# A change to a kernel

A Trainium2 kernel in raw Bass. Each change is traced through the code before it is run; then its result is given, and at the end why.

## The inputs

From the reference program:

~~~python
D_MODEL = 1024
BATCH = 1
SEQ = 512
DEPTH = 2
HEAD_DIM = 64
GROUP_HEADS = 4
GROUP_WIDTH = GROUP_HEADS * HEAD_DIM
N_GROUPS = 4
D_MIX = N_GROUPS * GROUP_WIDTH
NSA_HEADS = GROUP_HEADS
GDN_HEADS = GROUP_HEADS
MLSTM_HEADS = GROUP_HEADS
CMP_STRIDE = 16
CMP_BLOCK = 2 * CMP_STRIDE
CMP_HIDDEN = 256
SLC_BLOCK = 64
N_SLC = 16
N_LOCAL_SLC = 2
WINDOW = 512
Q_BLOCK = 128
FORCE = 1e6
N_BUCKETS = 32
MAX_DISTANCE = 128
SC_WIDTH = 3
GDN_CONV = 4
GDN_CHUNK = 64
MLSTM_CHUNK = 64
D_FF = 2816
N_SUBLAYERS = 3
EPS = 1e-6
D_IN = sum(s for _, s in IN_LAYOUT)
D_MIX_2 = D_MODEL
D_SGU = D_MIX_2 // 2
SGU_GROUPS = 4
SGU_GROUP_DIM = D_SGU // SGU_GROUPS
CHUNK = 128
D_ATTN = D_MIX_2 - D_SGU
N_HEADS = 4
HEAD_DIM_2 = D_ATTN // N_HEADS // 2
V_HEAD_DIM = 2 * HEAD_DIM_2
ROT_DIM = HEAD_DIM_2 // 4
ROPE_THETA = 500000.0
CONV_WIDTH = 3
D_IN_2 = 2 * D_SGU + 3 * D_ATTN
_first_inputs = second_inputs
_narrow_inputs = second_inputs
_drawn_inputs = setup_inputs
def setup_inputs(seed=0):
    out = dict(first_inputs(seed))
    for name, value in second_inputs(seed + 1).items():
        if name != "x":
            out[name + "_2"] = value
    return out
def setup_inputs(seed=0):
    import zlib
    import numpy as np
    out = dict(_drawn_inputs(seed))
    spreads = {}
    factors = {'q_norm_g': 8.0,
     'k_norm_g': 8.0,
     'gdn_norm_g': 8.0,
     'mlstm_norm_g': 8.0,
     'mix_norm_g': 2.828,
     'lambda_q1_2': 4.917,
     'lambda_k1_2': 3.483}
    for name, (base, spread) in spreads.items():
        noise = np.random.default_rng([zlib.crc32(name.encode()), seed]).standard_normal(out[name].shape)
        drawn = base * np.exp(spread * noise) if base else spread * noise
        out[name] = jnp.asarray(drawn.astype(out[name].dtype))
    for name, factor in factors.items():
        out[name] = (out[name] * factor).astype(out[name].dtype)
    return out
~~~

## The kernel

This version passes the check below. Parts that the changes do not touch are left out, as marked.

~~~python
from contextlib import ExitStack
import numpy as np
import concourse.bass as bass
from concourse import mybir
F32 = mybir.dt.float32
F32R = mybir.dt.float32r
I32 = mybir.dt.int32
ALU = mybir.AluOpType
ACT = mybir.ActivationFunctionType
AX = mybir.AxisListType
P = 128
T = 512
TT = T // P
# ... lines 14 to 88 left out
H = 4
# ... lines 90 to 129 left out
    at = {}
# ... lines 131 to 199 left out
    at = {}
# ... lines 201 to 214 left out
    for h, (p, q) in enumerate(((7, 0), (10, 0), (13, 0), (16, 1))):
        put(p, q, "values", h)
    for n in range(19):
        p, q = divmod(34 + 5 * n // 2, 4)
        put(p, q, "attend", n)
    for h, t in enumerate((((13, 2), (13, 3), (14, 1), (14, 2)), ((16, 0), (16, 1), (16, 3), (17, 1)),
                           ((18, 1), (18, 3), (19, 1), (19, 2)))):
        for name, (p, q) in zip(("y_reduce", "y_scale", "y_turn", "y_out"), t):
            put(p, q, name, h)
    for h, (p, q) in enumerate(((15, 0), (17, 3), (19, 2))):
        put(p, q, "y_split", h)
    put(19, 1, "out_third")
    put(19, 1, "gelu_u")
    put(19, 3, "u_mul")
    put(19, 3, "u_split")
    return at
PLACE2 = places2()
X_ID, X_ONE, X_BO, X_CM, X_CMT, X_SA, X_CS, X_SG, X_EPS = 0, P, 2 * P, 3 * P, 4 * P, 5 * P, 5 * P + 4, 5 * P + 32, 5 * P + 33
X_E64 = X_EPS + 1
X_MS = X_E64 + 1
X_TRI = X_MS + NCOL
X_ROT = X_TRI + P
X_IF = X_ROT + P
X_I2 = X_IF + 1
X_END = X_I2 + 32
WARM = 4
W2 = T // 2
HALVES = (slice(0, W2), slice(W2, T))
MS_BANK = (6, 5)
LAST_BANK = ((0, 1), (4, 5), (6, 7), (2, 3))
SUMS = slice(3 * P, 3 * P + TT)
ADA_PARTS = ((0, 4), (4, 8), (8, 14), (14, 16))
FIRST_COUNTS = {"w_in0": 704, "w_in1": 704, "w_hi": 88, "w_lo": 88, "w_used": 88, "sil": 4, "g_mul": 4, "g_hi": 44,
    "g_lo": 44, "x_new": 24, "x_mid": 16, "ada_in0": 480, "ada_in1": 480, "ada_in2": 96, "ada_in3": 96, "ada_sum": 72,
    "ada_done": 36, "mod_set": 10, "pool": 31, "sumsq": 3, "ms": 6, "ln": 19, "rstd": 6, "last_sq": 6, "hf": 48,
    "h_hi": 48, "h_lo": 48, "mixc_in0": 16, "mixc_in1": 16, "mixc_in2": 16, "mixc_in3": 16, "pm": 30, "cv": 24,
# ... lines 251 to 257 stand in the diff
    "a_v6": 1, "a_yc": 4, "a_exp": 4, "a_cmp": 9, "a_cv": 8,
    "a_s": 32, "a_l": 32, "a_nm": 8, "a_e": 32, "a_t": 32,
    "a_tc": 32, "a_pv": 32, "a_yv": 20, "y_hi": 8, "y_lo": 8, "x_half": 3, "half_ps": 3, "x_part": 8, "c_zero": 4, "o_used": 6, "sq0": 7,
    "r_in0": 352, "r_in1": 288, "q_sum": 80, "q_hi": 140, "q_lo": 140,
    "q_p": 200, "q_c": 20, "q_v": 160, "q_s": 60, "t_s": 8, "t_hi": 8, "t_lo": 8, "t_d": 2}
SECOND_COUNTS = {"w_in0": 704, "w_in1": 704, "w_hi": 88, "w_lo": 88, "w_used": 88, "sil": 22, "g_mul": 22, "g_hi": 22,
    "g_lo": 22, "x_new": 16, "ada_in0": 16, "ada_in1": 16, "mod_set": 1, "pool": 26, "sumsq": 2, "ms": 4,
    "ln": 12, "rstd": 4, "last_sq": 4, "hf": 32, "h_hi": 32, "h_lo": 32, "pm": 20, "conv_silu": 8, "b_pool": 1,
    "b_cv": 3, "b_ss": 1, "b_rs": 1, "n_sq": 4, "n_ss": 4, "n_rs": 4, "n_out": 4, "d_vt": 4, "d_vd": 4,
    "o_sq": 4, "o_v": 12, "o_rs": 4, "o_t": 4, "c_kt": 8, "c_v1": 8, "c_vt": 4, "c_a": 4, "c_v2": 8, "c_qd": 8,
    "c_z": 44, "c_xu": 88, "c_u": 4, "c_uc": 4, "c_w": 4, "a_v": 32, "a_cv": 16, "a_s": 32, "a_l": 32,
    "a_nm": 16, "a_e": 32, "a_t": 16, "a_tc": 16, "a_pv": 16, "a_yv": 16, "y_hi": 8, "y_lo": 8, "x_half": 2, "half_ps": 2}
ADA_START = {"ada_in0": 16, "ada_in1": 16, "ada_in2": 16, "ada_in3": 16}
def later(i):
    return not isinstance(i, int) or i > 0
def unit_d(u):
    return u // (2 * TT) * 2 + u % 2, u % (2 * TT) // 2
def wt_count(u):
    return sum(2 if unit_d(v)[1] < TT - 1 else 1 for v in range(u + 1))
def n_ar(k):
    return 5 + k
def n_mr(k):
    return 6 + k
def n_cols(k):
    return 7 + k
def n_bg(k):
    return 8 + k
def n_em(k):
    return 3 + k
def n_egc(k):
    return 4 * k - 3
def n_b_cx(k):
    return k
def n_b_y(k):
    return 2 * k + 1
def n_b_sq(k):
    return 2 * k + 2
def n_d_dd(k):
    return 4 * k - 2
def n_d_rc(k):
    return 4 * k - 1
def n_d_od(k):
    return 4 * k
def n_o_red(k):
    return 4 * k - 3
def n_o_nrm(k):
    return 4 * k - 2
def n_o_y(k):
    return 4 * ((k - 1) // 2) + (k - 1) % 2 + 3
def n_c_ktc(k):
    return k
# ... lines 309 to 319 stand in the diff
    return (3, 5, 9, 11)[k - 1]
def n_c_p0(k):
    return (4, 6, 10, 12)[k - 1]
def n_c_qk(k):
    return 11 + 2 * k
def n_c_kd(k):
    return 12 + 2 * k
def n_c_vtc(k):
    return k
def n_c_seg(k):
    return 2 + k
def n_c_x0(k):
    return 18 + k
def n_c_egp(k):
    return 22 + k
def n_a_hc(k):
    return k + 1
def n_a_hb(k):
    return 3 + k
def n_a_hd(k):
    return 4 + k
def n_a_hr(k):
    return 5 + k
def n_a_hid(k):
    return 6 + k
def n_a_vcz(k):
    return 7 + k
def n_a_kcf(k):
    return 8 + k
def n_a_kcq(k):
    return 9 + k
def n_a_vcb(k):
    return 10 + k
def n_a_kcn(k):
    return 14 + k
def n_a_yrc(i):
# ... lines 356 to 396 left out
def build(nc, a, out):
    ctx = ExitStack()
    with ctx:
# ... lines 400 to 523 left out
        SEG = [htv(f"SEG{h}", h, [P, TT, P]) for h in range(H)]
        ZZ = SEG
# ... lines 526 to 529 left out
        TMP = [pmv(f"TMP{i}", 40 + i, [P, TT, P]) for i in range(2)]
        NK = TMP
# ... lines 532 to 596 left out
        ident = cst[:, X_ID:X_ID + P]
# ... lines 598 to 600 left out
        causalT = cst[:, X_CMT:X_CMT + P]
# ... lines 602 to 605 left out
        bank = [ctx.enter_context(nc.psum_tensor(f"bank{i}", [P, 512], F32)) for i in range(8)]
# ... lines 607 to 610 left out
        def bc(ap, shape):
            return ap.broadcast_to(shape)
        S = Names()
        layer_sems = []
        names = {}
        def sem(name, layered=True):
            s = ctx.enter_context(nc.semaphore(name))
            if layered:
                layer_sems.append(s)
                names[s.num] = name
            return s
        S.const_in = sem("const_in", False)
        S.x_in = sem("x_in", False)
        S.x_turned = sem("x_turned", False)
        S.x_copied = sem("x_copied", False)
        S.tab_in = sem("tab_in", False)
        S.tab_set = sem("tab_set", False)
        S.bias_ps = sem("bias_ps", False)
        S.bias_sb = sem("bias_sb", False)
        S.bias_out = sem("bias_out", False)
        S.skew_in = sem("skew_in", False)
        S.bm_ps = sem("bm_ps", False)
        S.bm_set = sem("bm_set", False)
        S.cb_set = sem("cb_set", False)
        S.fin = sem("fin", False)
        S.stored = sem("stored", False)
        S.pos_in = sem("pos_in", False)
        S.trig_v = sem("trig_v", False)
        S.trig_a = sem("trig_a", False)
        S.flat = sem("flat", False)
        S.cond = sem("cond", False)
        S.sq0 = sem("sq0")
        S.sq0_used = sem("sq0_used", False)
        S.ada0_done = sem("ada0_done", False)
        S.w_in0 = sem("w_in0")
        S.w_in1 = sem("w_in1")
        S.w_hi = sem("w_hi")
        S.w_lo = sem("w_lo")
        S.w_used = sem("w_used")
        S.sil = sem("sil")
        S.g_mul = sem("g_mul")
        S.g_hi = sem("g_hi")
        S.g_lo = sem("g_lo")
        S.x_new = sem("x_new")
        S.x_mid = sem("x_mid")
        S.x_part = sem("x_part")
        S.r_in0 = sem("r_in0")
        S.r_in1 = sem("r_in1")
        S.r_in = [S.r_in0, S.r_in1]
        S.q_sum = sem("q_sum")
        S.q_hi = sem("q_hi")
        S.q_lo = sem("q_lo")
        S.q_p = sem("q_p")
        S.q_c = sem("q_c")
        S.q_v = sem("q_v")
        S.q_s = sem("q_s")
        S.t_s = sem("t_s")
        S.t_hi = sem("t_hi")
        S.t_lo = sem("t_lo")
        S.t_d = sem("t_d")
        S.c_zero = sem("c_zero")
        S.o_used = sem("o_used")
        S.x_half = sem("x_half")
        S.par_in = sem("par_in", False)
        S.ada_in0 = sem("ada_in0")
        S.ada_in1 = sem("ada_in1")
        S.ada_in2 = sem("ada_in2")
        S.ada_in3 = sem("ada_in3")
        S.ada_sum = sem("ada_sum")
        S.ada_done = sem("ada_done")
        S.mod_set = sem("mod_set")
        S.pool = sem("pool")
        S.sumsq = sem("sumsq")
        S.ms = sem("ms")
        S.ln = sem("ln")
        S.rstd = sem("rstd")
        S.last_sq = sem("last_sq")
        S.half_ps = sem("half_ps")
        S.hf = sem("hf")
        S.h_hi = sem("h_hi")
        S.h_lo = sem("h_lo")
        S.mixc_in0 = sem("mixc_in0")
        S.mixc_in1 = sem("mixc_in1")
        S.mixc_in2 = sem("mixc_in2")
        S.mixc_in3 = sem("mixc_in3")
        S.pm = sem("pm")
        S.cv = sem("cv")
        S.conv_silu = sem("conv_silu")
        S.g_sig = sem("g_sig")
        S.sm_v = sem("sm_v")
        S.sm_a = sem("sm_a")
        S.ar_ps = sem("ar_ps")
        S.colp = sem("colp")
        S.b_pool = sem("b_pool")
        S.b_cv = sem("b_cv")
        S.b_ss = sem("b_ss")
        S.b_rs = sem("b_rs")
        S.n_sq = sem("n_sq")
        S.n_ss = sem("n_ss")
        S.n_rs = sem("n_rs")
        S.n_out = sem("n_out")
        S.d_nmp = sem("d_nmp")
        S.d_nm = sem("d_nm")
        S.d_vt = sem("d_vt")
        S.d_vd = sem("d_vd")
        S.d_one = sem("d_one")
        S.d_s = sem("d_s")
        S.d_wd = sem("d_wd")
        S.d_wt = sem("d_wt")
        S.d_nd = sem("d_nd")
        S.d_post = sem("d_post")
        S.d_sv = sem("d_sv")
        S.o_sq = sem("o_sq")
        S.o_v = sem("o_v")
        S.o_rs = sem("o_rs")
        S.o_t = sem("o_t")
        S.c_kt = sem("c_kt")
        S.c_v1 = sem("c_v1")
        S.c_vt = sem("c_vt")
        S.c_a = sem("c_a")
        S.c_bp = sem("c_bp")
        S.c_gp = sem("c_gp")
        S.c_grp = sem("c_grp")
        S.c_v2 = sem("c_v2")
        S.c_kk = sem("c_kk")
        S.c_kq = sem("c_kq")
        S.c_qd = sem("c_qd")
        S.c_xt = sem("c_xt")
        S.c_nk = sem("c_nk")
        S.c_z = sem("c_z")
        S.c_zc = sem("c_zc")
        S.c_xz = sem("c_xz")
        S.c_xu = sem("c_xu")
        S.c_zp = sem("c_zp")
        S.c_pu = sem("c_pu")
        S.c_u = sem("c_u")
        S.c_uc = sem("c_uc")
        S.c_w = sem("c_w")
        S.c_wc = sem("c_wc")
        S.c_wp = sem("c_wp")
        S.c_vn = sem("c_vn")
        S.c_o = sem("c_o")
        S.c_od = sem("c_od")
        S.c_sp = sem("c_sp")
        S.c_st = sem("c_st")
        S.a_x2 = sem("a_x2")
        S.a_x2h = sem("a_x2h")
        S.a_x2l = sem("a_x2l")
        S.a_v = sem("a_v")
        S.a_v6 = sem("a_v6")
        S.a_yc = sem("a_yc")
        S.a_exp = sem("a_exp")
        S.a_cmp = sem("a_cmp")
        S.a_cv = sem("a_cv")
        S.a_s = sem("a_s")
        S.a_l = sem("a_l")
        S.a_nm = sem("a_nm")
        S.a_e = sem("a_e")
        S.a_t = sem("a_t")
        S.a_tc = sem("a_tc")
        S.a_pv = sem("a_pv")
        S.a_yv = sem("a_yv")
        S.y_hi = sem("y_hi")
        S.y_lo = sem("y_lo")
        S.w_in = [S.w_in0, S.w_in1]
        S.ws_in = S.ada_in0
        S.bs_in = S.ada_in1
        S.ws_set = S.b_pool
        S.lam_v = S.b_cv
        S.lam_ps = S.b_ss
        S.lam_e = S.b_rs
        S.gelu = S.conv_silu
        S.rot_ps = S.c_kt
        S.rot_cos = S.c_qd
        S.rot_sin = S.c_v1
        S.rot_x = S.c_v2
        S.va_t = S.d_vt
        S.va_sb = S.d_vd
        S.vg_t = S.c_vt
        S.vg_sb = S.c_a
        S.mixed = S.c_u
        S.mix_b = S.c_uc
        S.mix_y = S.c_w
        S.s_ps = S.a_s
        S.s_max = S.a_l
        S.s_neg = S.a_nm
        S.s_exp = S.a_e
        S.s_small = S.a_v
        S.s_diff = S.a_cv
        S.s_t = S.a_t
        S.s_tsb = S.a_tc
        S.s_val = S.a_pv
        S.s_y = S.a_yv
        S.f_tap = S.c_z
        S.f_conv = S.c_xu
        S.ada_in = [S.ada_in0, S.ada_in1, S.ada_in2, S.ada_in3]
        S.ada0_in = S.ada_in
# ... lines 808 to 815 left out
        def at(s, n):
            return base[s.num] + n
# ... lines 818 to 821 left out
        def _(sp):
            sp.dma_start(cst[:, :], a["cst"]).then_inc(S.const_in, 16)
            sp.dma_start(xin[:, :, :], a["x"].rearrange("(t p) d -> p t d", p=P)).then_inc(S.x_in, 16)
            sp.dma_start(cond[:, :], bc(a["c"], [P, D])).then_inc(S.const_in, 16)
# ... lines 826 to 950 left out
            def layer2(l):
# ... lines 952 to 954 left out
                sp.dma_start(BS[:, :, :], bc(a["sgu_b"][l], [P, 4, P])).then_inc(S.bs_in, 16)
# ... lines 956 to 970 left out
        def _(act):
# ... lines 972 to 1166 left out
            def inverse_root(dst, src, scale, bias, out):
# ... lines 1168 to 1170 left out
                act.activation(dst, dst, ACT.Exp, scale=-0.5).then_inc(out, 1)
            def inverse_roots(ns):
# ... lines 1173 to 1179 left out
                for n in ns:
                    o = bank[NORM_BANK[n]]
                    act.activation(o[:, :], o[:, :], ACT.Exp, scale=-0.5).then_inc(S.n_rs, 1)
            def head_out(n):
                act.wait_ge(S.o_v, at(S.o_v, n_o_red(n + 1)))
                inverse_root(HR[:, :, :], HR[:, :, :], 1.0 / HD, eps, S.o_rs)
            def weights_d(u):
# ... lines 1187 to 1190 left out
                act.activation(WT_[:, u % 2, j * P:(j + 1) * P], WD[:, u % 2, :], ACT.Exp,
                               bias=COL[:, j, K_A + h:K_A + h + 1]).then_inc(S.d_wt, 1)
                if j < TT - 1:
                    act.activation(WT_[:, u % 2, (j + 1) * P:], NM[h][:, (j + 1) * P:], ACT.Exp,
                                   bias=COL[:, j, K_A + h:K_A + h + 1]).then_inc(S.d_wt, 1)
            def softmax_a(n, h):
# ... lines 1197 to 1204 left out
                if n < 2 * TT and h == H - 1:
                    act.wait_ge(S.a_nm, at(S.a_nm, n + 1))
                    w = (i + 1) * P
                    for g in range(H):
                        act.activation(LL[b][:, g, 0:w], LL[b][:, g, 0:w], ACT.Exp,
                                       bias=MX[:, 4 * (b + 1) + g:4 * (b + 1) + g + 1],
                                       accum_out=SM[:, i % 2, 4 * (b + 1) + g:4 * (b + 1) + g + 1]).then_inc(S.a_e, 1)
            def step(name, *k):
                r = slice(R_F, R_F + 8)
                if name == "gates":
                    act.activation(sma[r, :], par[r, C_SMA:C_SMA + 1], ACT.Exp).then_inc(S.sm_a, 1)
                    act.wait_ge(S.sm_v, at(S.sm_v, 2))
                    act.activation(smt[r, :], smt[r, :], ACT.Exp, scale=-1.0).then_inc(S.sm_a, 1)
# ... lines 1218 to 1227 left out
                elif name == "gate_exps":
                    act.wait_ge(S.sm_v, at(S.sm_v, n_cols(1)))
                    act.activation(EM[:, :, :], COL[:, :, K_M:K_M + 4], ACT.Exp, scale=-1.0).then_inc(S.sm_a, 1)
                    act.activation(EGC[:, :, :], COL[:, :, K_GC:K_GC + 4], ACT.Exp).then_inc(S.sm_a, 1)
# ... lines 1232 to 1242 left out
                    inverse_roots(k)
                elif name == "d_reduce":
                    head_out(0)
                elif name == "a":
                    softmax_a(*k)
                elif name == "silu":
                    for i in range(k[0], k[0] + 2):
                        act.wait_ge(S.cv, at(S.cv, 4 * (i + 1)))
                        act.activation(pm[:, PC_Q + CONVS[i], :], cv[:, i % 2, :], ACT.Silu).then_inc(S.conv_silu, 1)
                    log_exp()
                elif name == "hid_exp":
                    act.wait_ge(S.a_v, at(S.a_v, n_a_hb(1)))
                    act.activation(HIE[:, :, :], HID[:, :, :], ACT.Exp, scale=-1.0).then_inc(S.a_exp, 1)
                elif name == "keys_norm":
                    act.wait_ge(S.a_cmp, at(S.a_cmp, 5))
                    inverse_root(KCQ[:, :], bank[5][:, 160:192], 1.0 / HD, eps, S.a_exp)
                elif name == "c_exp":
                    act.wait_ge(S.a_cv, at(S.a_cv, 4))
                    act.activation(LC[:, :, :, :], LC[:, :, :, :], ACT.Exp).then_inc(S.a_exp, 1)
                elif name == "c_turn":
                    act.wait_ge(S.a_cmp, at(S.a_cmp, 7))
                    act.activation(PCT[:, :, :], bank[5][:, :].rearrange("p (t c) -> p t c", t=TT), ACT.Copy).then_inc(S.a_exp, 1)
            def steps(p, q):
                for s in PLACE.get((p, q), ()):
                    step(*s)
            def mixers_in():
                hi_in(3, KT)
                steps(1, 3)
                for p in range(2, N_MIX):
                    for q in range(4):
                        if q == split_at(p):
                            hi_in(p + 2, KT if p + 2 < N_MIX else NE)
                        steps(p, q)
                inverse_roots(range(4, 8))
            def mix_c():
                for p in range(2):
                    act.wait_ge(S.c_vt, at(S.c_vt, p + 1))
# ... lines 1280 to 1288 stand in the diff
                act.wait_ge(S.o_rs, at(S.o_rs, 2))
                for t in range(TT):
                    mm = act.activation(YA[:, t, :], YA[:, t, :], ACT.Copy, scale=HR[:, 0, t:t + 1])
                mm.then_inc(S.o_v, 1)
                act.wait_ge(S.pm, at(S.pm, N_IN))
                for j in range(2):
                    act.activation(pm[:, PC_Z + j, :], pm[:, PC_Z + j, :], ACT.Silu)
                for h in range(H):
                    act.wait_ge(S.c_xt, at(S.c_xt, h + 1))
                    act.activation(XX[h][:, :, :], bank[TURN_BANK[h]][:, :].rearrange("p (t c) -> p t c", t=TT),
                                   ACT.Copy).then_inc(S.c_a, 1)
                for k in range(1, 7):
                    for h in range(H):
                        act.wait_ge(S.c_z, at(S.c_z, 4 * k + h - 3))
                        if k == 1:
                            act.wait_ge(S.c_v2, at(S.c_v2, n_c_kd(h + 1)))
                        r, c = (slice(HD, P), slice(0, HD)) if k == 6 else (slice(0, P), slice(0, P))
                        act.activation(ZZ[h][r, :, c], bank[h][r, :].rearrange("p (t c) -> p t c", t=TT)[:, :, c],
                                       ACT.Copy).then_inc(S.c_zc, 1)
                    if k == 1:
                        log_exp()
                        act.wait_ge(S.b_ss, at(S.b_ss, 1))
                        inverse_root(bank[5][:, :], bank[5][:, :], 1.0 / (2 * P), eps, S.b_rs)
                    elif k == 2:
                        act.wait_ge(S.o_v, at(S.o_v, n_o_y(2)))
                        early_high(4)
                    elif k == 3:
                        act.wait_ge(S.o_v, at(S.o_v, n_o_y(4)))
                        early_high(0)
                    elif k == 4:
                        act.wait_ge(S.n_out, at(S.n_out, len(HEAD_NORMS) + 2))
                        early_high(2)
                    elif k == 5:
                        hi_third(U_OUT + 2, NE)
                for p in range(2):
                    act.wait_ge(S.c_gp, at(S.c_gp, p + 1))
                    act.activation(EGP[p][:, :], bank[4 + p][:, :], ACT.Exp).then_inc(S.c_a, 1)
# ... lines 1326 to 1401 left out
            def attend(n):
# ... lines 1403 to 1410 left out
                if n < 16:
                    w = (n % TT + 1) * P
                    act.wait_ge(S.s_neg, at(S.s_neg, n + 1))
                    for m in range(2):
                        act.activation(LG[b][:, m, 0:w], LG[b][:, m, 0:w], ACT.Exp, bias=NX2[:, b, m:m + 1],
                                       scale=HD ** -0.5, accum_out=SM2[:, b, m:m + 1]).then_inc(S.s_exp, 1)
            def y_root(h):
                act.wait_ge(S.o_v, at(S.o_v, 3 * h + 1))
                inverse_root(HR2[:, :, h], HR2[:, :, h], 1.0 / P, eps, S.o_rs)
            def step2(name, *k):
                if name == "lam":
                    act.wait_ge(S.lam_ps, at(S.lam_ps, 1))
                    act.activation(LE[:, :], bank[6][:, 0:2], ACT.Exp).then_inc(S.lam_e, 1)
# ... lines 1424 to 1428 left out
                elif name == "v_roots":
# ... lines 1430 to 1434 left out
                    for g in range(4):
                        act.activation(bank[2 + g][:, :], bank[2 + g][:, :], ACT.Exp, scale=-0.5).then_inc(S.n_rs, 1)
# ... lines 1437 to 1547 left out
        def _(dve):
# ... lines 1549 to 1636 left out
            def chunk(f, sub, q0, q1, u, half, c=None):
                def strassen(q, last):
# ... lines 1639 to 1653 left out
                    total(f, q, 5, bank[4][:, :].rearrange("p (e t) -> p e t", e=2), bc(u2s.unsqueeze(1), [P, 2, W2]), xvs[:, :, :])
# ... lines 1655 to 1859 left out
            def hid():
# ... lines 1861 to 1865 left out
                dve.tensor_tensor(HID[:, :, :], HID[:, :, :], bc(HIC[:, :].unsqueeze(2), [P, 4, 32]), ALU.add).then_inc(S.a_v, 1)
# ... lines 1867 to 1889 left out
            def compressed_max():
# ... lines 1891 to 1900 left out
                dve.tensor_tensor(l, l, bc(MXC[:, :, :].rearrange("p t h -> p (t h)").unsqueeze(2), [P, TT * H, 32]),
# ... lines 1902 to 1912 left out
            def compressed_add(j):
# ... lines 1914 to 1916 left out
                c = CFC[:, 2 * j:2 * j + 2, :].rearrange("p t h -> p (t h)").unsqueeze(2)
                dve.tensor_tensor(YC[:, :, :].rearrange("p t (h d) -> p (t h) d", h=H),
                                  bank[5][:, :].rearrange("p (g d) -> p g d", d=HD), bc(c, [P, 2 * H, HD]),
# ... lines 1920 to 1927 left out
            def head_scale(n, od):
                dve.wait_ge(S.o_rs, at(S.o_rs, n + 1))
                o = od[:, :, :].rearrange("p t (h d) -> p (t h) d", h=H)
                dve.tensor_tensor(o, o, bc(HR[:, :, :].rearrange("p t h -> p (t h)").unsqueeze(2), [P, TT * H, HD]),
                                  ALU.mult).then_inc(S.o_v, 1)
            def head_tiles(n, gain, tile):
                for j in range(2):
                    dve.wait_ge(S.o_t, at(S.o_t, 2 * n + j + 1))
                    y = pm[:, tile + j, :]
                    dve.scalar_tensor_tensor(y, bank[2 + j][:, :], col(gain), y, ALU.mult, ALU.mult).then_inc(S.o_v, 1)
            def numden(h):
# ... lines 1939 to 1949 left out
                dve.tensor_tensor(ODD[:, :, h * HD:(h + 1) * HD], nd[:, :, 0:HD],
                                  bc(DD[:, :, 1:2], [P, TT, HD]), ALU.mult).then_inc(S.d_post, 1)
            def diagonal(u):
# ... lines 1953 to 1955 left out
                dve.tensor_tensor(WD[:, u % 2, :], NM[h][:, j * P:(j + 1) * P], causalT, ALU.add).then_inc(S.d_wd, 1)
# ... lines 1957 to 1970 left out
            def combine(i):
# ... lines 1972 to 1982 left out
                cc = lambda b: bc(CF[:, 4 * b:4 * b + 4].unsqueeze(2), [P, H, HD])
# ... lines 1984 to 2099 left out
                    dve.tensor_scalar(pm[:, t, :], bank[2 if d == 2 else d % 2][:, :], par[:, C_BIN + t:C_BIN + t + 1], None,
                                      ALU.add).then_inc(S.pm, 1)
                for d in range(2):
                    keep(d)
                lo_in(3, KT)
                steps(1, 3)
                for p in range(2, N_MIX):
                    for q in range(4):
                        if q == 3 and p in UNIT:
                            keep(UNIT[p])
                        if q == split_at(p):
                            lo_in(p + 2, KT if p + 2 < N_MIX else NE)
                        steps(p, q)
                combine(TT - 1)
                compressed_add(1)
                for n in range(4, 8):
                    norm_out(n)
            def mix_c():
                v4 = lambda b: bank[b][:, :].rearrange("p (t c) -> p t c", t=TT)
                for p in range(2):
                    dve.wait_ge(S.c_kt, at(S.c_kt, p + 1))
                    dve.tensor_copy(KTM[p][:, :, :], v4(p)).then_inc(S.c_v1, 1)
                for p in range(2):
                    dve.wait_ge(S.c_bp, at(S.c_bp, p + 1))
                    dve.wait_ge(S.c_vt, at(S.c_vt, 2))
                    dve.tensor_tensor(KBT[p][:, :], pm[:, PC_K + p, :], bank[4 + p][:, :], ALU.mult).then_inc(S.c_v1, 1)
                dve.wait_ge(S.o_sq, at(S.o_sq, 2))
                dve.tensor_reduce(HR[:, 0, :], YQ[:, :, :], AX.X, ALU.add).then_inc(S.o_v, 1)
                dve.wait_ge(S.sm_v, at(S.sm_v, n_bg(1)))
                dve.wait_ge(S.c_v1, at(S.c_v1, n_c_ktc(2)))
                dve.wait_ge(S.c_a, at(S.c_a, n_c_vtc(2)))
                def cols(h):
                    return slice(h % 2 * HD, (h % 2 + 1) * HD)
                def scaled_k(h):
                    dve.tensor_tensor(KB[h // 2][:, :, cols(h)], KTM[h // 2][:, :, cols(h)], bc(BG[:, :, h:h + 1], [P, TT, HD]),
                                      ALU.mult).then_inc(S.c_v1, 1)
# ... lines 2136 to 2147 stand in the diff
                    dve.tensor_tensor(NN[h][:, :, :], v4(4 + h % 2), SEG[h][:, :, :], ALU.mult).then_inc(S.c_v2, 1)
                def first_inverse(h):
                    dve.wait_ge(S.c_v2, at(S.c_v2, n_c_nn(h + 1)))
                    dve.tensor_tensor(PP[h][:, :, :], NN[h][:, :, :], bc(LM[:, 0, :].unsqueeze(1), [P, TT, P]),
                                      ALU.mult).then_inc(S.c_v2, 1)
                    dve.wait_ge(S.c_v2, at(S.c_v2, n_c_n0(h + 1)))
                    dve.scalar_tensor_tensor(PP[h][:, :, :], PP[h][:, :, :], -1.0, bc(ident.unsqueeze(1), [P, TT, P]),
                                             ALU.mult, ALU.add).then_inc(S.c_v2, 1)
                def queries(h):
                    dve.wait_ge(S.c_kq, at(S.c_kq, h + 1))
                    dve.tensor_tensor(QK[h][:, :, :], v4(KQ_BANK[h]), SEG[h][:, :, :], ALU.mult).then_inc(S.c_v2, 1)
# ... lines 2159 to 2172 stand in the diff
                    if p == 0:
                        dve.wait_ge(S.mixc_in0, at(S.mixc_in0, 16))
                    for h in (2 * p, 2 * p + 1):
                        first_inverse(h)
                for h in range(H):
                    queries(h)
                    decayed_k(h)
                def early_low(i0):
                    for n in range(2):
                        i = i0 + n
                        dve.wait_ge(S.y_hi, at(S.y_hi, (3, 5, 1)[i0 // 2] + n))
                        dve.tensor_tensor(YL[i][:, :], pm[:, Y_EARLY[i], :], YH[i][:, :].bitcast(F32), ALU.subtract).then_inc(S.y_lo, 1)
                def level(k, last=False):
                    for h in range(H):
                        u = 4 * k + h - 4
                        if not last:
                            dve.wait_ge(S.c_xz, at(S.c_xz, u + 1))
                            dve.tensor_tensor(XX[h][:, :, :], XX[h][:, :, :], v4(4 + h % 2), ALU.subtract).then_inc(S.c_xu, 1)
                        dve.wait_ge(S.c_zp, at(S.c_zp, u + 1))
                        if last:
                            r, c = slice(0, HD), slice(HD, P)
                            dve.tensor_scalar(PP[h][r, :, c], v4(6 + h % 2)[r, :, c], -1.0, None, ALU.mult).then_inc(S.c_pu, 1)
                            if h == 1:
                                early_low(4)
                        else:
                            dve.tensor_tensor(PP[h][:, :, :], PP[h][:, :, :], v4(6 + h % 2), ALU.subtract).then_inc(S.c_pu, 1)
                for k in range(1, 7):
                    level(k, k == 6)
                    if k == 1:
                        for h in (2, 3):
                            scaled_k(h)
                            scaled_v(h)
                        for j in range(2):
                            dve.wait_ge(S.o_t, at(S.o_t, 2 + j + 1))
                            dve.tensor_scalar(pm[:, PA_Q + j, :], bank[A_BANK[j]][:, :], col(C_MIXA + j), None,
                                              ALU.mult).then_inc(S.o_v, 1)
# ... lines 2209 to 2212 left out
                for p in range(2):
                    early_low(2 * p)
                    dve.wait_ge(S.c_u, at(S.c_u, p + 1))
                    dve.tensor_copy(UU[p][:, :, :], v4(p)).then_inc(S.c_uc, 1)
# ... lines 2217 to 2437 left out
            def y_scale(h):
                dve.wait_ge(S.o_rs, at(S.o_rs, h + 1))
                o = YD[:, :, h * P:(h + 1) * P]
                dve.tensor_tensor(o, o, bc(HR2[:, :, h:h + 1], [P, TT, P]), ALU.mult).then_inc(S.o_v, 1)
            def y_out(h):
                dve.wait_ge(S.o_t, at(S.o_t, h + 1))
# ... lines 2444 to 2457 left out
            def step2(name, *k):
# ... lines 2459 to 2471 left out
                elif name == "v_bias":
                    dve.wait_ge(S.bs_in, at(S.bs_in, 16))
                    for g in range(4):
                        dve.wait_ge(S.mixed, at(S.mixed, g + 1))
                        dve.tensor_tensor(pm[:, QV + g, :].rearrange("p (t c) -> p t c", t=TT),
                                          bank[2 + g][:, :].rearrange("p (t c) -> p t c", t=TT),
                                          bc(BS[:, g:g + 1, :], [P, TT, P]), ALU.add).then_inc(S.mix_b, 1)
# ... lines 2479 to 2595 left out
        def _(pool):
# ... lines 2597 to 2612 left out
                    if m > 1:
                        pool.wait_ge(S.pool, at(S.pool, 2 * (2 * KT - 3) + m - 1))
                    sq = rstd[:, :] if m % 2 else hf[:, 0, :]
                    pool.tensor_tensor(sumsq[:, :], sumsq[:, :], sq, ALU.add).then_inc(S.pool, 1)
                pool.wait_ge(S.pool, at(S.pool, 2 * (2 * KT - 3) + KT - 3))
                pool.sem_inc(S.sumsq, 1)
            def mixers_in():
                pool.wait_ge(S.pm, at(S.pm, 1))
                pool.memset(VD[:, :, :, HD:HD + 1], 1.0).then_inc(S.d_one, 1)
                for n in range(4):
                    tile = HEAD_NORMS[n][0]
                    pool.wait_ge(S.pm, at(S.pm, landed(tile)))
                    if n >= 2:
                        pool.wait_ge(S.n_ss, at(S.n_ss, n - 1))
                    pool.tensor_tensor(NSQ[n], pm[:, tile, :], pm[:, tile, :], ALU.mult).then_inc(S.n_sq, 1)
                pool.wait_ge(S.d_post, at(S.d_post, n_d_od(H)))
                pool.tensor_tensor(OQD[:, :, :], ODD[:, :, :], ODD[:, :, :], ALU.mult).then_inc(S.o_sq, 1)
                pool.wait_ge(S.n_ss, at(S.n_ss, 4))
                for n in range(4, 8):
                    pool.wait_ge(S.conv_silu, at(S.conv_silu, 2 if n < 6 else 6))
                    tile = HEAD_NORMS[n][0]
                    pool.tensor_tensor(NSQ[n], pm[:, tile, :], pm[:, tile, :], ALU.mult).then_inc(S.n_sq, 1)
                pool.wait_ge(S.pm, at(S.pm, landed(PB_C + 1)))
                for j in range(2):
                    y = pm[:, PB_C + j, :]
                    pool.tensor_tensor(y, y, pm[:, PB_X + j, :], ALU.mult).then_inc(S.b_pool, 1)
                pool.wait_ge(S.pm, at(S.pm, landed(PB_B + 1)))
                for j in range(2):
                    pool.wait_ge(S.b_cv, at(S.b_cv, 3 * (j + 1)))
                    y = pm[:, PB_B + j, :]
                    pool.tensor_tensor(y, y, pm[:, PB_X + j, :], ALU.mult).then_inc(S.b_pool, 1)
                    pool.wait_ge(S.b_pool, at(S.b_pool, n_b_y(j + 1)))
                    pool.tensor_tensor(pm[:, PB_C + j, :], y, y, ALU.mult).then_inc(S.b_pool, 1)
                pool.wait_ge(S.a_yc, at(S.a_yc, 4))
                pool.tensor_tensor(YQ[:, :, :], YA[:, :, :], YA[:, :, :], ALU.mult).then_inc(S.o_sq, 1)
            def head_out(n, ready, count):
                pool.wait_ge(ready, at(ready, count))
                pool.tensor_tensor(OQ[:, :, :], OD[:, :, :], OD[:, :, :], ALU.mult).then_inc(S.o_sq, 1)
            def mix_c():
                def level(k):
                    for h in range(H):
                        u = 4 * k + h - 4
                        if u >= 2:
                            pool.wait_ge(S.c_z, at(S.c_z, u - 1))
                        else:
                            pool.wait_ge(S.c_v2, at(S.c_v2, n_c_p0(2 * h + 2)))
                        pool.tensor_tensor(NK[h % 2][:, :, :], NN[h][:, :, :],
                                           bc(LM[:, k:k + 1, :], [P, TT, P]), ALU.mult).then_inc(S.c_nk, 1)
                pool.wait_ge(S.c_a, at(S.c_a, n_c_seg(TT * H)))
                for k in range(1, 6):
                    level(k)
                pool.wait_ge(S.c_nk, at(S.c_nk, 20))
                for h in range(H):
                    pool.wait_ge(S.c_pu, at(S.c_pu, 17 + h))
                    if h:
                        pool.wait_ge(S.c_zero, at(S.c_zero, h))
                    pool.memset(PP[h][HD:P, :, 0:HD], 0.0).then_inc(S.c_zero, 1)
                pool.wait_ge(S.c_zero, at(S.c_zero, H))
                pool.wait_ge(S.c_a, at(S.c_a, n_c_egp(2)))
                pool.wait_ge(S.c_kq, at(S.c_kq, H))
                for p in range(2):
                    y = pm[:, PC_Q + p, :]
                    pool.tensor_tensor(y, y, EGP[p][:, :], ALU.mult).then_inc(S.c_qd, 1)
                pool.memset(SSt[:, :, :, :], 0.0).then_inc(S.c_qd, 1)
            def compressed_bias():
                pool.wait_ge(S.skew_in, 32)
                sk = CSKEW[:, :, :].rearrange("p h (c s) -> p c h s", s=16)
                for n in range(32):
                    c = 31 - n
                    mm = pool.tensor_copy(cb[:, :, :, n], sk[:, c:c + 8 * TT - 7:8, :, 0])
                mm.then_inc(S.cb_set, 1)
            def ffn(f, n, ubase, udn, between=None):
                def sums(q, i):
                    raw, w = RW[kind(q)], 2 * TT
                    a11, a12, a22, a21 = (raw[:, n * TT:(n + 1) * TT, :] for n in range(4))
                    out, x, y, op = ((sA[:, 0:TT, :], a21, a22, ALU.add), (sA[:, TT:w, :], sA[:, 0:TT, :], a11, ALU.subtract),
                                     (sB[:, 0:TT, :], a12, sA[:, TT:w, :], ALU.subtract), (sB[:, TT:w, :], a11, a21, ALU.subtract))[i]
                    if i == 0:
                        pool.wait_ge(S.r_in[kind(q)], at(S.r_in[kind(q)], 16 * raw_count(f, q)))
                    elif i < 3:
                        pool.wait_ge(S.q_sum, of(S.q_sum, f, 4, 0, count(4, 0, q) + i))
                    pool.tensor_tensor(out, x, y, op).then_inc(S.q_sum, 1)
                def block_sum(t, x, y):
                    pool.tensor_tensor(tF[t][:, :, :], x[:, :, :], y[:, :, :], ALU.subtract).then_inc(S.t_s, 1)
                (h11, h21), (h12, h22) = HB
                h0 = 2 * KT * n + KT
                pool.wait_ge(S.h_lo, at(S.h_lo, h0 + KT))
# ... lines 2700 to 2743 left out
            def layer2(l):
                square_sum(-KT, 0)
                pool.wait_ge(S.ws_in, at(S.ws_in, 16))
                pool.tensor_tensor(WS[:, :, :], WS[:, :, :], bc(tri.unsqueeze(1), [P, 4, P]), ALU.mult).then_inc(S.ws_set, 1)
# ... lines 2748 to 2769 left out
        def _(pe):
            pe.wait_ge(S.const_in, 32)
            pe.wait_ge(S.x_in, 16)
            for k in range(KT):
                for t in range(TT):
                    mm = pe.transpose(bank[k][:, t * P:(t + 1) * P], xin[:, t, k * P:(k + 1) * P], ident)
# ... lines 2776 to 2993 left out
            def warm(count, b=7):
                for _ in range(count):
                    pe.matmul(bank[b][:, 0:2 * P], ident, cst[:, 0:2 * P], start=True, stop=True)
# ... lines 2997 to 3039 left out
            def turn_tiles(b, src, sem):
                for t in range(TT):
                    mm = pe.transpose(bank[b][:, t * P:(t + 1) * P], src(t), ident)
                mm.then_inc(sem, 1)
            def head_out(n, src=None, b=2):
                pe.wait_ge(S.o_v, at(S.o_v, n_o_nrm(n + 1)))
                for j in range(2):
                    turn_tiles(b + j, lambda t: (src or OD)[:, t, j * P:(j + 1) * P], S.o_t)
# ... lines 3048 to 3089 left out
            def attention_a(n, h):
# ... lines 3091 to 3103 left out
                if n:
# ... lines 3105 to 3108 left out
                    for t in range(i + 1):
                        mm = pe.transpose(bank[6 + h % 2][:, t * P:(t + 1) * P], LL[b][:, h, t * P:(t + 1) * P], ident)
# ... lines 3111 to 3113 left out
            def step(name, *k):
# ... lines 3115 to 3129 left out
                elif name == "d_scales":
                    pe.wait_ge(S.d_vd, at(S.d_vd, 2))
                    for h in range(H):
                        pe.matmul(bank[SCALE_BANK[h]][:, :], bc(ident[0:4, h:h + 1], [4, P]), MR[0:4, :], start=True,
# ... lines 3134 to 3201 left out
                for p in range(3, N_MIX):
                    pe.wait_ge(S.w_lo, at(S.w_lo, U_IN + p + 1))
                    if p in UNIT:
                        d = UNIT[p]
                        pe.wait_ge(S.pm, at(S.pm, d - 1))
                        for q in range(4):
                            if p == 3:
                                quarter_third(bank[d % 2][:, :], q)
                            else:
                                quarter(bank[d % 2][:, :], buffer(p), q)
                            steps(p, q)
                    else:
                        compress((p - 12) // 2)
                        steps(p, 3)
                values_a(2 * TT - 1, H - 1)
                pe.wait_ge(S.pm, at(S.pm, N_IN))
                pe.wait_ge(S.a_tc, at(S.a_tc, 8 * H))
                for n in range(4, 8):
                    head_sum(n)
            def mix_c():
                pe.wait_ge(S.conv_silu, at(S.conv_silu, 4))
                pe.wait_ge(S.a_l, at(S.a_l, 8 * H))
                for p in range(2):
                    turn_tiles(2 + p, lambda t: pm[:, PC_V + p, t * P:(t + 1) * P], S.c_vt)
                pe.wait_ge(S.a_yv, at(S.a_yv, n_a_y(TT - 1)))
                pe.wait_ge(S.a_yc, at(S.a_yc, 3))
                for p in range(2):
                    r = R_BE + 2 * p
                    for e in range(2):
                        mm = pe.matmul(bank[4 + p][half(e), :], bc(ident[:, r + e:r + e + 1], [P, HD]), pm[:, PS, :],
                                       start=True, stop=True)
                    mm.then_inc(S.c_bp, 1)
                pe.wait_ge(S.n_out, at(S.n_out, 6))
                for p in range(2):
                    turn_tiles(p, lambda t: pm[:, PC_K + p, t * P:(t + 1) * P], S.c_kt)
                pe.wait_ge(S.c_v1, at(S.c_v1, n_c_ktc(2)))
# ... lines 3238 to 3243 stand in the diff
                def by_key(p, b0, r, sem):
                    for t in range(TT):
                        for e in range(2):
                            mm = pe.matmul(bank[b0 + e][:, t * P:(t + 1) * P],
                                           pm[half(e), PC_K + p, t * P:(t + 1) * P], r[half(e), t * P:(t + 1) * P],
                                           start=True, stop=True)
                            if t == TT - 1:
                                mm.then_inc(sem, 1)
                def turn_first(h):
                    pe.wait_ge(S.c_v2, at(S.c_v2, n_c_p0(h + 1)))
# ... lines 3254 to 3260 stand in the diff
                warm(2, 3)
                turn_first(1)
                warm(4, 3)
                turn_first(2)
                warm(2, 3)
                turn_first(3)
                by_key(1, KQ_BANK[2], pm[:, PC_Q + 1, :], S.c_kq)
                def block64(t, e):
                    return slice(t * P + e * HD, t * P + (e + 1) * HD)
                def corner(t):
                    return slice(t * P + HD, (t + 1) * P)
                def square(k, h, last):
                    u = 4 * k + h - 4
                    pe.wait_ge(S.c_zc, at(S.c_zc, u + 1))
                    if later(k - 1) or h >= 2:
                        pe.wait_ge(S.c_pu, at(S.c_pu, u - 1))
                    if k == 1 and h < 2:
                        pe.wait_ge(S.c_a, at(S.c_a, n_c_x0(h + 3)))
                        pe.wait_ge(S.c_v2, at(S.c_v2, n_c_qk(h + 1)))
                    if k == 2 and h == 0:
                        pe.wait_ge(S.o_v, at(S.o_v, n_o_y(4)))
                    if k == 2 and h == 1:
                        pe.wait_ge(S.n_out, at(S.n_out, len(HEAD_NORMS) + 2))
                    if last:
                        for t in range(TT):
                            mm = pe.matmul(bank[6 + h % 2][half(0), corner(t)], ZZ[h][half(1), t, half(0)], PP[h][half(1), t, half(1)],
                                           start=True, stop=True)
                    else:
                        for t in range(TT):
                            for e in range(2):
                                mm = pe.matmul(bank[4 + h % 2][half(e), block64(t, e)], PP[h][half(e), t, half(e)],
                                               ZZ[h][half(e), t, half(e)], start=True, stop=True)
                        mm.then_inc(S.c_xz, 1)
                        for t in range(TT):
                            for e in range(2):
                                mm = pe.matmul(bank[6 + h % 2][half(e), block64(t, e)], ZZ[h][half(e), t, half(e)],
                                               PP[h][half(e), t, half(e)], start=True, stop=True)
                    mm.then_inc(S.c_zp, 1)
                def decay_rows(p):
                    r = R_AL + 2 * p
                    for e in range(2):
                        mm = pe.matmul(bank[4 + p][half(e), :], bc(ident[:, r + e:r + e + 1], [P, HD]), pm[:, PS, :],
                                       start=True, stop=True)
                    mm.then_inc(S.c_gp, 1)
                def level(k, last=False):
                    for h in range(H):
                        if not last:
                            pe.wait_ge(S.c_nk, at(S.c_nk, 4 * k + h - 3))
                        if k == 1:
                            pe.wait_ge(S.c_a, at(S.c_a, n_c_x0(h + 1)))
# ... lines 3311 to 3336 left out
                for j in range(2):
                    turn_tiles(A_BANK[j], lambda t: YA[:, t, j * P:(j + 1) * P], S.o_t)
# ... lines 3339 to 3388 left out
            def mix_c_scan():
                pe.wait_ge(S.c_pu, at(S.c_pu, 24))
                pe.wait_ge(S.c_zero, at(S.c_zero, H))
                pe.wait_ge(S.c_v1, at(S.c_v1, n_c_kb(H)))
                pe.wait_ge(S.c_v1, at(S.c_v1, n_c_vb(H)))
# ... lines 3394 to 3459 left out
            def attend(n):
# ... lines 3461 to 3471 left out
                if 2 <= n < 18:
# ... lines 3473 to 3478 left out
                    for t in range(u % TT + 1):
                        mm = pe.transpose(bank[4][:, t * P:(t + 1) * P], AD[u % 2][:, t * P:(t + 1) * P], ident)
# ... lines 3481 to 3493 left out
            def y_turn(h):
# ... lines 3495 to 3500 left out
                turn_tiles(7, lambda t: YD[:, t, h * P:(h + 1) * P], S.o_t)
# ... lines 3502 to 3632 left out
            def turn_x(t, half, m0, m1, done):
                for m in range(m0, m1):
                    mm = pe.transpose(bank[LAST_BANK[t][half]][:, m % TT * P:(m % TT + 1) * P], XG[m][:, t * P:(t + 1) * P], ident)
# ... lines 3636 to 3710 left out
    at, o = {}, 0
    for n, w in SPLIT:
        at[n] = np.arange(o, o + w)
# ... lines 3714 to 3794 left out
~~~

## The check

Each version is built for the chip and then run in the instruction-level simulator with its race detector on. The run must end, and the outputs must be finite and agree with the reference within bounds. A version can fail by a data race, a semaphore race, a deadlock, NaN or inf, wrong values, a read of memory that it has not written, or a refusal by the build. The simulator fills memory that was never written with NaN and refuses most reads of bytes that still belong to an earlier tile.

## Change 1, to the kernel above

~~~diff
--- before.py
+++ after.py
@@ -251,7 +251,7 @@
     "conv_silu": 6, "g_sig": 2, "sm_v": 9, "sm_a": 5, "ar_ps": 1, "colp": 1, "b_pool": 6, "b_cv": 6, "b_ss": 1,
     "b_rs": 1, "n_sq": 8, "n_ss": 8, "n_rs": 8, "n_out": 10, "d_nmp": 4, "d_nm": 4, "d_vt": 2, "d_vd": 2,
     "d_one": 1, "d_s": 16, "d_wd": 16, "d_wt": 28, "d_nd": 4, "d_post": 16, "d_sv": 16, "o_sq": 3, "o_v": 12,
-    "o_rs": 3, "o_t": 6, "c_kt": 2, "c_v1": 16, "c_vt": 2, "c_a": 24, "c_bp": 2, "c_gp": 2, "c_grp": 4,
+    "o_rs": 3, "o_t": 6, "c_kt": 2, "c_v1": 12, "c_vt": 2, "c_a": 24, "c_bp": 2, "c_gp": 2, "c_grp": 4,
     "c_v2": 20, "c_kk": 4, "c_kq": 4, "c_qd": 3, "c_xt": 4, "c_nk": 20, "c_z": 24, "c_zc": 24, "c_xz": 20,
     "c_xu": 20, "c_zp": 24, "c_pu": 24, "c_u": 2, "c_uc": 2, "c_w": 2, "c_wc": 2, "c_wp": 3, "c_vn": 8,
     "c_o": 4, "c_od": 4, "c_sp": 3, "c_st": 12, "a_x2": 10, "a_x2h": 2, "a_x2l": 2, "a_v": 15,
@@ -309,11 +309,9 @@
 def n_c_kbt(k):
     return 2 + k
 def n_c_kb(k):
-    return (5, 9, 13, 15)[k - 1]
+    return 3 + 2 * k
 def n_c_vb(k):
-    return (6, 11, 14, 16)[k - 1]
-def n_c_tmp(k):
-    return (7, 8, 10, 12)[k - 1]
+    return 4 + 2 * k
 def n_c_nn(k):
     return (1, 2, 7, 8)[k - 1]
 def n_c_n0(k):
@@ -1280,9 +1278,9 @@
                     act.activation(VTM[p][:, :, :], bank[2 + p][:, :].rearrange("p (t c) -> p t c", t=TT),
                                    ACT.Copy).then_inc(S.c_a, 1)
                 for h in range(H):
-                    act.wait_ge(S.c_v1, at(S.c_v1, n_c_tmp(h + 1)))
+                    act.wait_ge(S.c_grp, at(S.c_grp, h + 1))
                     for t in range(TT):
-                        act.activation(SEG[h][:, t, :], TMP[h % 2][:, t, :], ACT.Exp,
+                        act.activation(SEG[h][:, t, :], bank[h][:, t * P:(t + 1) * P], ACT.Exp,
                                        bias=NGC[:, t, h:h + 1]).then_inc(S.c_a, 1)
                 act.wait_ge(S.o_v, at(S.o_v, n_o_red(2)))
                 inverse_root(HR[:, 0:1, :], HR[:, 0:1, :], 1.0 / (2 * P), eps, S.o_rs)
@@ -2136,12 +2134,6 @@
                 def scaled_v(h):
                     dve.tensor_tensor(VB[h // 2][:, :, cols(h)], VTM[h // 2][:, :, cols(h)],
                                       bc(COL[:, :, K_BE + h:K_BE + h + 1], [P, TT, HD]), ALU.mult).then_inc(S.c_v1, 1)
-                def masked(h):
-                    dve.wait_ge(S.c_grp, at(S.c_grp, h + 1))
-                    if h >= 2:
-                        dve.wait_ge(S.c_a, at(S.c_a, n_c_seg(TT * (h - 1))))
-                    dve.tensor_tensor(TMP[h % 2][:, :, :], v4(h), bc(causalT.unsqueeze(1), [P, TT, P]),
-                                      ALU.add).then_inc(S.c_v1, 1)
                 def keys(h):
                     dve.wait_ge(S.c_a, at(S.c_a, n_c_seg(TT * (h + 1))))
                     dve.wait_ge(S.c_kk, at(S.c_kk, h + 1))
@@ -2159,14 +2151,9 @@
                 def decayed_k(h):
                     dve.tensor_tensor(KD[h // 2][:, :, cols(h)], KTM[h // 2][:, :, cols(h)], bc(SEG[h][:, :, P - 1:P], [P, TT, HD]),
                                       ALU.mult).then_inc(S.c_v2, 1)
-                scaled_k(0)
-                scaled_v(0)
-                masked(0)
-                masked(1)
-                scaled_k(1)
-                masked(2)
-                scaled_v(1)
-                masked(3)
+                for h in range(2):
+                    scaled_k(h)
+                    scaled_v(h)
                 for p in range(2):
                     for h in (2 * p, 2 * p + 1):
                         keys(h)
@@ -3238,6 +3225,8 @@
                 pe.wait_ge(S.c_a, at(S.c_a, n_c_vtc(2)))
                 for h in range(H):
                     pe.matmul(bank[h][:, :], bc(ident[:, R_AL + h:R_AL + h + 1], [P, P]), pm[:, PS, :], start=True,
+                              stop=False)
+                    pe.matmul(bank[h][:, :], ident, bc(causalT.unsqueeze(1), [P, TT, P]), start=False,
                               stop=True).then_inc(S.c_grp, 1)
                 pe.wait_ge(S.c_v1, at(S.c_v1, n_c_kbt(2)))
                 pe.wait_ge(S.n_out, at(S.n_out, 8))
@@ -3254,7 +3243,7 @@
                     turn_tiles(TURN_BANK[h], lambda t: PP[h][:, t, :], S.c_xt)
                 by_key(0, 4, KBT[0][:, :], S.c_kk)
                 by_key(0, KQ_BANK[0], pm[:, PC_Q, :], S.c_kq)
-                pe.wait_ge(S.c_v1, at(S.c_v1, n_c_tmp(H)))
+                pe.wait_ge(S.c_a, at(S.c_a, n_c_seg(TT * H)))
                 pe.wait_ge(S.c_v2, at(S.c_v2, n_c_nn(2)))
                 by_key(1, 4, KBT[1][:, :], S.c_kk)
                 turn_first(0)
~~~

### Trace

1. The diff, hunk by hunk.
 - FIRST_COUNTS: `"c_v1"` goes from 16 to 12.
 - Index helpers: `n_c_kb` becomes 3+2k, `n_c_vb` becomes 4+2k, and `n_c_tmp` goes.
 - ACT `mix_c`: the wait moves from `S.c_v1` to `S.c_grp` at h+1. The `Exp` input moves from `TMP[h % 2]` to PSUM `bank[h]`, in column blocks of 128.
 - DVE `mix_c`: `masked(h)` goes, with its waits on `c_grp` and `c_a`.
 - DVE call order: k0, v0, k1, v1, with no masking between.
 - PE: each of banks 0 to 3 gets a second matmul, `ident` by a repeated `causalT`. The first becomes `stop=False` and the increment moves to the second.
 - PE: the wait on `n_c_tmp(H)` becomes `c_a` at `n_c_seg(TT * H)`.

2. Does the `c_v1` total match its increments? Two KTM copies give 1 and 2. Two KBT products give 3 and 4, matching `n_c_kbt(k) = 2 + k`. The loop `for h in range(2)` gives k0=5, v0=6, k1=7, v1=8. In `if k == 1`, `for h in (2, 3)` gives k2=9, v2=10, k3=11, v3=12. The helpers return 5, 7, 9, 11 and 6, 8, 10, 12. The total of 12 equals the new constant, so the base of the next layer matches. SECOND_COUNTS has its own 8 for the aliased `rot_sin`, untouched. The scan waits `n_c_kb(H)`=11 and `n_c_vb(H)`=12, both reached.

3. Are `c_grp` and `c_a` still right? PE increments `c_grp` once per h, on the second matmul only, giving 4 as declared. ACT adds 2 for VTM, 16 for SEG (values 3 to 18), 4 for XX (19 to 22, matching `n_c_x0`) and 2 for EGP (23, 24). That is 24, unchanged. `n_c_seg(4)`=6, `n_c_seg(8)`=10 and `n_c_seg(16)`=18 name the last activation of h=0, 1 and 3.

4. Does PSUM hold the right sum when ACT reads? For h=0, `start=True, stop=False` clears the bank's bits over all 128 partitions and overwrites 512 columns with the decay row. The second, `start=False`, finds those bits set and adds. The Trainium skill's PSUM page states this rule, and no other group is opened in the same bank between the two. Matmuls complete in program order, so the increment on the second covers both. ACT waits `c_grp` at 1 for bank 0, at 3 for bank 2 and at 4 for bank 3. While ACT reads bank h, PE writes bank h+1 or later, which is a different bank.

5. Is the second matmul legal and equal to the mask? Stationary `ident` is [128,128]. The moving operand has 4 x 128 = 512 columns, with a zero-step middle dimension, against a 512-column output in one bank. Partition dimension 0 steps normally. A moving pattern of three dimensions against a two-dimensional output has equal counts. Whether the builder demands equal rank is not printed; the Trainium skill does not say. `matmul` computes `lhsT.T @ rhs`, so the identity returns `causalT[p, c]` in each of the four blocks, which is what `bc(causalT.unsqueeze(1), [P, TT, P])` added before. Both come from `cst`, whose load PE waited for at `const_in`.

6. Could the identity product give NaN? An infinite entry in `causalT` would, through 0 times inf. The fill of that constant is left out. A finite large negative gives 0 in every other term and stays finite in fp32. The old result was also row plus mask, then `Exp` with bias, so rounding is of the same kind. Nothing printed shows an infinity, so this stays a small risk.

7. Are banks 0 to 3 released before they are overwritten? Before the group matmuls, PE waits `c_v1` at 2 (banks 0 and 1 copied out) and `c_a` at 2 (banks 2 and 3 copied out). Afterwards the only reader of those rows is ACT. PE issues `by_key(0, 4, ...)` on banks 4 and 5, then `by_key(0, KQ_BANK[0], ...)`, before the changed wait. The value of `KQ_BANK[0]` is left out. In the old text this call also preceded the wait for DVE's masked reads of banks 0 to 3, so one of those banks there would already have been unordered against `masked(h)`. That leaves the pair outside 0 to 3. Later writers follow `c_a` at 18, after all sixteen reads.

8. Does the new PE wait close a cycle? PE needs `c_a` 18. ACT needs `c_grp` 1 to 4, all issued earlier on PE, and no longer needs DVE here. DVE's `keys(0)` needs `c_a` 6 and `c_kk` 1, and `keys(1)` needs `c_a` 10 and `c_kk` 2. Both `c_kk` come from the first `by_key`, ahead of the changed wait. `n_c_nn(2)` is then reachable, with no cycle.

9. Which orders did ACT lose with the old `c_v1` wait? It reads `NGC`. Formerly DVE had passed `sm_v` at `n_bg(1)`=9 before masking. Now the chain is DVE KTM copies, `c_v1` 2, PE, `c_grp`, ACT. The writer of `NGC` is left out. If it is DVE in the mixer steps, that write precedes the KTM copies on a FIFO queue, and their completion increments carry it through. The file relies on that pattern in loops where only the last `mm` increments.

10. Is the first write into `SEG` still after old uses of its bytes? The old chain additionally covered KBT and the reduction `HR[:, 0, :] <- YQ`. An alias of `YQ` with the `htv` region would now race; the placement of `YQ` is left out. The earlier matmul users of that region precede the group matmuls on PE, and `c_grp` follows them. No printed line shows an alias.

11. Do readers of SEG and users of TMP still order? `keys(h)` waits `n_c_seg(TT * (h + 1))`, so NN reads a complete SEG. `queries` and `decayed_k` follow all four `keys`. TMP is now only `NK`. Pool writes it after `c_a` 18, which follows PE's waits on `n_out` 6 and the KTM copies. It has no earlier content to preserve, and every NK slot is written before PE's `c_nk` waits. KB and VB for h=0 and 1 use disjoint column halves and need only BG, KTM and VTM, all waited for above.

12. Weighing: counts, PSUM accumulation, bank release and wait order all close. The riskiest new access is ACT reading `bank[h]` directly, closed by `act.wait_ge(S.c_grp, at(S.c_grp, h + 1))` and released by PE's `c_a` wait at 18. Remaining doubt lies in the unseen placement of `YQ`, the writer of `NGC`, the mask's fill and the operand rank. The forecast is that it passes.

Verdict before the run: it passes the check (chance of passing: 83 in 100).

### Result

The version passed the check.

## Why change 1 passed

A near version was refused by the build:

~~~text
ValueError: I-11990 (InstTensorTensor): ins[0], tensor 'bank0', is in PSUM, which the Pool engine (nc.gpsimd) cannot read or write, and the compiler refuses it. Issue this instruction on nc.vector or nc.scalar, or give it a tensor in SBUF
  line 2732, in _: layer1(l)
  line 2726, in layer1: mix_c()
  line 2656, in mix_c: masked(h)
  line 2644, in masked: pool.tensor_tensor(TMP[h % 2][:, :, :], bank[h][:, :].rearrange("p (t c) -> p t c", t=TT),
~~~

From that version to this one (the hunks that bear on the fault; 2 others are left out):

~~~diff
--- before.py
+++ after.py
@@ -1280,7 +1279,7 @@
                                    ACT.Copy).then_inc(S.c_a, 1)
                 for h in range(H):
-                    act.wait_ge(S.c_tm, at(S.c_tm, h + 1))
+                    act.wait_ge(S.c_grp, at(S.c_grp, h + 1))
                     for t in range(TT):
-                        act.activation(SEG[h][:, t, :], TMP[h % 2][:, t, :], ACT.Exp,
+                        act.activation(SEG[h][:, t, :], bank[h][:, t * P:(t + 1) * P], ACT.Exp,
                                        bias=NGC[:, t, h:h + 1]).then_inc(S.c_a, 1)
                 act.wait_ge(S.o_v, at(S.o_v, n_o_red(2)))
@@ -2638,10 +2637,4 @@
                 pool.tensor_tensor(OQ[:, :, :], OD[:, :, :], OD[:, :, :], ALU.mult).then_inc(S.o_sq, 1)
             def mix_c():
-                def masked(h):
-                    pool.wait_ge(S.c_grp, at(S.c_grp, h + 1))
-                    if h >= 2:
-                        pool.wait_ge(S.c_a, at(S.c_a, n_c_seg(TT * (h - 1))))
-                    pool.tensor_tensor(TMP[h % 2][:, :, :], bank[h][:, :].rearrange("p (t c) -> p t c", t=TT),
-                                       bc(causalT.unsqueeze(1), [P, TT, P]), ALU.add).then_inc(S.c_tm, 1)
                 def level(k):
                     for h in range(H):
@@ -2653,6 +2646,4 @@
                         pool.tensor_tensor(NK[h % 2][:, :, :], NN[h][:, :, :],
                                            bc(LM[:, k:k + 1, :], [P, TT, P]), ALU.mult).then_inc(S.c_nk, 1)
-                for h in range(H):
-                    masked(h)
                 pool.wait_ge(S.c_a, at(S.c_a, n_c_seg(TT * H)))
                 for k in range(1, 6):
@@ -3235,4 +3226,6 @@
                 for h in range(H):
                     pe.matmul(bank[h][:, :], bc(ident[:, R_AL + h:R_AL + h + 1], [P, P]), pm[:, PS, :], start=True,
+                              stop=False)
+                    pe.matmul(bank[h][:, :], ident, bc(causalT.unsqueeze(1), [P, TT, P]), start=False,
                               stop=True).then_inc(S.c_grp, 1)
                 pe.wait_ge(S.c_v1, at(S.c_v1, n_c_kbt(2)))
@@ -3251,5 +3244,5 @@
                 by_key(0, 4, KBT[0][:, :], S.c_kk)
                 by_key(0, KQ_BANK[0], pm[:, PC_Q, :], S.c_kq)
-                pe.wait_ge(S.c_tm, at(S.c_tm, H))
+                pe.wait_ge(S.c_a, at(S.c_a, n_c_seg(TT * H)))
                 pe.wait_ge(S.c_v2, at(S.c_v2, n_c_nn(2)))
                 by_key(1, 4, KBT[1][:, :], S.c_kk)
~~~

The mask now enters through PE. `stop=False` leaves each of banks 0 to 3 open, and `pe.matmul(bank[h][:, :], ident, bc(causalT.unsqueeze(1), [P, TT, P]), start=False,` adds `causalT` to each 128-column block. The first matmul has set the bits of all 512 columns, so the second adds rather than overwrites; that rule is on the Trainium skill's PSUM page. `c_grp` rises only on the second matmul, and ACT waits for it before `bank[h][:, t * P:(t + 1) * P]` is read.

The easiest break was the release of those banks, since DVE's `masked` reads and their `c_v1` count are gone. `pe.wait_ge(S.c_a, at(S.c_a, n_c_seg(TT * H)))` waits for count 18, the last of ACT's sixteen reads, before `by_key(1, 4, ...)` and the later bank writers.

The near version added the mask with `pool.tensor_tensor(TMP[h % 2][:, :, :], bank[h][:, :]...`. Its message names `ins[0]`, tensor `bank0`, as PSUM that Pool cannot read or write. The deciding rule there comes from the message, and the skill states the same. Here the only reader of the masked row in PSUM is ScalarE, which may read PSUM, and PE does the addition. No chip run is shown (not run).

The trace in hindsight. The forecast was right. Step 4 decided it, with step 7 for the release of the banks. One statement in step 11 is false: KB and VB do not need only BG, KTM and VTM, because `scaled_v` also reads `COL[:, :, K_BE + h:K_BE + h + 1]`. DVE's wait on `sm_v` at `n_bg(1)` = 9 comes after `n_cols(1)` = 8, the count ACT waits for before it reads `COL`, so the forecast is not affected. Recounted: `c_v1` 2 + 2 + 4 + 4 = 12, `c_a` 2 + 16 + 4 + 2 = 24, and `n_c_seg(16)` = 18. The pass settles, for builder and simulator, the operand rank of step 5 and the mask's fill in step 6. It also shows no reported race over `NGC`, `YQ` or `KQ_BANK[0]`. Steps 6, 7, 9 and 10 rested on left-out lines; step 7 inferred the place of `KQ_BANK[0]` from the order of the earlier kernel.

To carry over. When a mask addition moves from an elementwise engine into a PSUM accumulation, check that the second matmul has `start=False` and carries the increment, that the new reader may access PSUM, and that the wait freeing the bank now counts that reader.
